# Seven-product (Strassen-Winograd) scheme for the first 512 contraction rows of the FFN gate and up projections

A Trainium2 kernel in Tile, reviewed for correctness before it was run.

## The reference

~~~python
import math
import jax
import jax.numpy as jnp
from jax import lax
import numpy as np
D_MODEL = 2048
BATCH = 1
SEQ = 256
DEPTH = 1
CHUNK = 64
PLE_DIM = 256
MIX_WIDTH = D_MODEL
SSM_WIDTH = MIX_WIDTH // 2
SSM_GROUP = 16
SSM_GROUPS = SSM_WIDTH // SSM_GROUP
SSM_STATE = 64
SB_WIDTH = MIX_WIDTH - SSM_WIDTH
SB_HEAD_DIM = 128
SB_HEADS = SB_WIDTH // SB_HEAD_DIM
Q_BLOCK = 128
D_FF = ((8 * D_MODEL // 3 + 255) // 256) * 256
EPS = 1e-6
DT_MIN = 1e-3
DT_MAX = 1e-1
LAMBDA_RE_MAX = -1e-4
kernel_name = "hybrid_s5_stickbreaking_macaron_layer"
def rms_norm(x, gain):
    xf = x.astype(jnp.float32)
    y = xf * lax.rsqrt(jnp.mean(xf * xf, axis=-1, keepdims=True) + EPS)
    return (y * gain.astype(jnp.float32)).astype(x.dtype)
def swiglu(h, w_gate, w_up, w_down):
    return (jax.nn.silu(h @ w_gate) * (h @ w_up)) @ w_down
def _ssm_combine(left, right):
    a_l, b_l = left
    a_r, b_r = right
    return a_l * a_r, a_r * b_l + b_r
def s5_mixer(u, lam_re, lam_im, b_re, b_im, c_re, c_im, log_dt, d_skip, w_glu, b_glu):
    bsz, seq, _ = u.shape
    f32 = jnp.float32
    lam = lax.complex(jnp.minimum(lam_re.astype(f32), LAMBDA_RE_MAX), lam_im.astype(f32))
    dt = jnp.exp(log_dt.astype(f32))[:, None]
    lam_bar = jnp.exp(lam * dt)
    b_bar = ((lam_bar - 1.0) / lam)[:, :, None] * lax.complex(b_re.astype(f32), b_im.astype(f32))
    c = lax.complex(c_re.astype(f32), c_im.astype(f32))
    d = d_skip.astype(f32).reshape(SSM_GROUPS, SSM_GROUP)
    n_chunks = seq // CHUNK
    u_c = u.astype(f32).reshape(bsz, n_chunks, CHUNK, SSM_GROUPS, SSM_GROUP).transpose(1, 0, 2, 3, 4)
    a_chunk = jnp.broadcast_to(lam_bar, (bsz, CHUNK, SSM_GROUPS, SSM_STATE))
    def step(state, u_k):
        bu = jnp.einsum("bcgh,gph->bcgp", u_k, b_bar)
        a_cum, s_in = lax.associative_scan(_ssm_combine, (a_chunk, bu), axis=1)
        s = s_in + a_cum * state[:, None]
        y = jnp.real(jnp.einsum("bcgp,ghp->bcgh", s, c)) + d * u_k
        return s[:, -1], y
    state0 = jnp.zeros((bsz, SSM_GROUPS, SSM_STATE), jnp.complex64)
    _, y = lax.scan(step, state0, u_c)
    y = y.transpose(1, 0, 2, 3, 4).reshape(bsz, seq, SSM_WIDTH)
    z = jax.nn.gelu(y)
    out = z * jax.nn.sigmoid(z @ w_glu.astype(f32) + b_glu.astype(f32))
    return out.astype(u.dtype)
def stick_breaking_attention(q, k, v):
    f32 = jnp.float32
    seq = q.shape[2]
    scale = SB_HEAD_DIM ** -0.5
    qf, kf, vf = q.astype(f32), k.astype(f32), v.astype(f32)
    outs = []
    for blk in range(seq // Q_BLOCK):
        q0 = blk * Q_BLOCK
        k_end = q0 + Q_BLOCK
        z = jnp.einsum("bhqd,bhkd->bhqk", qf[:, :, q0:k_end], kf[:, :, :k_end]) * scale
        q_pos = q0 + jnp.arange(Q_BLOCK)[:, None]
        k_pos = jnp.arange(k_end)[None, :]
        before = k_pos < q_pos
        log_keep = jnp.where(before, jax.nn.log_sigmoid(-z), 0.0)
        log_pass = lax.cumsum(log_keep, axis=3, reverse=True) - log_keep
        w = jnp.where(before, jnp.exp(jax.nn.log_sigmoid(z) + log_pass), 0.0)
        outs.append(jnp.einsum("bhqk,bhkd->bhqd", w, vf[:, :, :k_end]))
    return jnp.concatenate(outs, axis=2).astype(q.dtype)
def setup_inputs(seed: int = 0) -> dict:
    key = jax.random.key(seed)
    ks = iter(jax.random.split(key, 40))
    D, F = D_MODEL, D_FF
    G, H, P = SSM_GROUPS, SSM_GROUP, SSM_STATE
    def nrm(shape, scale):
        return scale * jax.random.normal(next(ks), shape, jnp.float32)
    def gain(n):
        return 1.0 + nrm((DEPTH, n), 0.02)
    n_idx = jnp.arange(P, dtype=jnp.float32)
    return {
        "x": nrm((BATCH, SEQ, D), 1.0),
        "p": nrm((DEPTH, BATCH, SEQ, PLE_DIM), 1.0),
        "ffn1_norm": gain(D),
        "ffn1_w_gate": nrm((DEPTH, D, F), D ** -0.5),
        "ffn1_w_up": nrm((DEPTH, D, F), D ** -0.5),
        "ffn1_w_down": nrm((DEPTH, F, D), F ** -0.5),
        "mix_norm": gain(D),
        "w_in": nrm((DEPTH, D, SSM_WIDTH + 3 * SB_WIDTH), D ** -0.5),
        "ssm_lambda_re": -0.5 + nrm((DEPTH, G, P), 0.01),
        "ssm_lambda_im": math.pi * jnp.broadcast_to(n_idx, (DEPTH, G, P)) + nrm((DEPTH, G, P), 0.01),
        "ssm_b_re": nrm((DEPTH, G, P, H), (2 * H) ** -0.5),
        "ssm_b_im": nrm((DEPTH, G, P, H), (2 * H) ** -0.5),
        "ssm_c_re": nrm((DEPTH, G, H, P), (2 * P) ** -0.5),
        "ssm_c_im": nrm((DEPTH, G, H, P), (2 * P) ** -0.5),
        "ssm_log_dt": jax.random.uniform(next(ks), (DEPTH, G), jnp.float32, math.log(DT_MIN), math.log(DT_MAX)),
        "ssm_d": nrm((DEPTH, SSM_WIDTH), 1.0),
        "ssm_w_glu": nrm((DEPTH, SSM_WIDTH, SSM_WIDTH), SSM_WIDTH ** -0.5),
        "ssm_b_glu": nrm((DEPTH, SSM_WIDTH), 0.01),
        "q_norm": gain(SB_HEAD_DIM),
        "k_norm": gain(SB_HEAD_DIM),
        "out_norm_ssm": gain(SSM_WIDTH),
        "out_norm_sb": gain(SB_WIDTH),
        "w_out": nrm((DEPTH, MIX_WIDTH, D), MIX_WIDTH ** -0.5),
        "ffn2_norm": gain(D),
        "ffn2_w_gate": nrm((DEPTH, D, F), D ** -0.5),
        "ffn2_w_up": nrm((DEPTH, D, F), D ** -0.5),
        "ffn2_w_down": nrm((DEPTH, F, D), F ** -0.5),
        "ple_norm": gain(D),
        "w_ple_gate": nrm((DEPTH, D, D), D ** -0.5),
        "w_ple_proj": nrm((DEPTH, PLE_DIM, D), PLE_DIM ** -0.5),
        "ple_post_norm": gain(D),
    }
def reference(x, p, ffn1_norm, ffn1_w_gate, ffn1_w_up, ffn1_w_down, mix_norm, w_in,
              ssm_lambda_re, ssm_lambda_im, ssm_b_re, ssm_b_im, ssm_c_re, ssm_c_im,
              ssm_log_dt, ssm_d, ssm_w_glu, ssm_b_glu, q_norm, k_norm,
              out_norm_ssm, out_norm_sb, w_out, ffn2_norm, ffn2_w_gate, ffn2_w_up,
              ffn2_w_down, ple_norm, w_ple_gate, w_ple_proj, ple_post_norm):
    bsz, seq, _ = x.shape
    for i in range(DEPTH):
        x = x + 0.5 * swiglu(rms_norm(x, ffn1_norm[i]), ffn1_w_gate[i], ffn1_w_up[i], ffn1_w_down[i])
        h = rms_norm(x, mix_norm[i])
        proj = h @ w_in[i]
        u = proj[..., :SSM_WIDTH]
        q = proj[..., SSM_WIDTH:SSM_WIDTH + SB_WIDTH].reshape(bsz, seq, SB_HEADS, SB_HEAD_DIM)
        k = proj[..., SSM_WIDTH + SB_WIDTH:SSM_WIDTH + 2 * SB_WIDTH].reshape(bsz, seq, SB_HEADS, SB_HEAD_DIM)
        v = proj[..., SSM_WIDTH + 2 * SB_WIDTH:].reshape(bsz, seq, SB_HEADS, SB_HEAD_DIM)
        y_ssm = s5_mixer(u, ssm_lambda_re[i], ssm_lambda_im[i], ssm_b_re[i], ssm_b_im[i],
                         ssm_c_re[i], ssm_c_im[i], ssm_log_dt[i], ssm_d[i], ssm_w_glu[i], ssm_b_glu[i])
        q = rms_norm(q, q_norm[i]).transpose(0, 2, 1, 3)
        k = rms_norm(k, k_norm[i]).transpose(0, 2, 1, 3)
        y_sb = stick_breaking_attention(q, k, v.transpose(0, 2, 1, 3))
        y_sb = y_sb.transpose(0, 2, 1, 3).reshape(bsz, seq, SB_WIDTH)
        mixed = jnp.concatenate([rms_norm(y_ssm, out_norm_ssm[i]), rms_norm(y_sb, out_norm_sb[i])], axis=-1)
        x = x + mixed @ w_out[i]
        x = x + 0.5 * swiglu(rms_norm(x, ffn2_norm[i]), ffn2_w_gate[i], ffn2_w_up[i], ffn2_w_down[i])
        gate = jax.nn.sigmoid(rms_norm(x, ple_norm[i]) @ w_ple_gate[i])
        e = (p[i] @ w_ple_proj[i]) * gate
        x = x + rms_norm(e, ple_post_norm[i])
    return x
_drawn_inputs = setup_inputs
def setup_inputs(seed=0):
    import zlib
    import numpy as np
    out = dict(_drawn_inputs(seed))
    spreads = {}
    factors = {'ffn1_norm': 7.188,
     'mix_norm': 4.053,
     'ssm_lambda_re': 200.0,
     'ssm_b_re': 3.282,
     'ssm_b_im': 3.354,
     'ssm_c_re': 3.289,
     'ssm_c_im': 3.296,
     'ssm_b_glu': 64.0,
     'q_norm': 8.0,
     'k_norm': 8.0,
     'out_norm_ssm': 58.72,
     'out_norm_sb': 51.536,
     'ffn2_norm': 24.95,
     'ple_norm': 64.0,
     'ple_post_norm': 200.0}
    for name, (base, spread) in spreads.items():
        noise = np.random.default_rng([zlib.crc32(name.encode()), seed]).standard_normal(out[name].shape)
        drawn = base * np.exp(spread * noise) if base else spread * noise
        out[name] = jnp.asarray(drawn.astype(out[name].dtype))
    for name, factor in factors.items():
        out[name] = (out[name] * factor).astype(out[name].dtype)
    return out
~~~

## The kernel before

This version passed the check below.

Parts that the change does not touch are left out, as marked.

~~~python
import math
from contextlib import ExitStack
import concourse.bass as bass
import concourse.tile as tile
from concourse import mybir
from concourse._compat import with_exitstack
from concourse.masks import make_identity
F32 = mybir.dt.float32
F32R = mybir.dt.float32r
I32 = mybir.dt.int32
AF = mybir.ActivationFunctionType
ALU = mybir.AluOpType
AX = mybir.AxisListType
P = 128
EPS = 1e-6
LAMBDA_RE_MAX = -1e-4
MAGIC = 12582912.0
LOG2E = 1.4426950408889634
LN2_HI = 0.693359375
LN2_LO = -2.12194440e-4
PI2_HI = 6.28125
PI2_MID = 0.0019350051879882812
PI2_LO = 2.0 * math.pi - PI2_HI - PI2_MID
NB = 512
SL = 4
COLUMNS = ["ffn1_norm", "mix_norm", "ffn2_norm", "ple_norm", "out_norm_ssm", "out_norm_sb", "ssm_b_glu", "ssm_d",
           "q_norm", "k_norm"]
@with_exitstack
def layer_kernel(ctx: ExitStack, tc: tile.TileContext, a: dict, shapes: dict, out: bass.AP):
    nc = tc.nc
    _, T, D = shapes["x"]
    F = shapes["ffn1_w_gate"][2]
    SW = shapes["ssm_d"][1]
    NG, NP = shapes["ssm_lambda_re"][1:]
    HC = shapes["ssm_b_re"][3]
    DH = shapes["q_norm"][1]
    NH = (shapes["w_in"][2] - SW) // 3 // DH
    PD = shapes["p"][3]
    TT = T // P
    ND = D // NB
    KD = D // P
    NF = F // NB
    NR = NG // 2
    NC = T // SL
    assert TT == 2 and NP == 64 and HC == 16 and DH == P and NC == 64 and SW == NH * DH
    cpool = ctx.enter_context(tc.tile_pool(name="const", bufs=1))
    xpool = ctx.enter_context(tc.tile_pool(name="xres", bufs=1))
    wp = ctx.enter_context(tc.tile_pool(name="wts", bufs=4))
    actp = ctx.enter_context(tc.tile_pool(name="act", bufs=1))
    comp = ctx.enter_context(tc.tile_pool(name="com", bufs=1))
    smp = ctx.enter_context(tc.tile_pool(name="small", bufs=10))
    dramp = ctx.enter_context(tc.tile_pool(name="scratch", bufs=1, space=bass.MemoryType.DRAM))
    accp = ctx.enter_context(tc.tile_pool(name="acc", bufs=4, space=bass.MemoryType.PSUM))
    auxp = ctx.enter_context(tc.tile_pool(name="aux", bufs=2, space=bass.MemoryType.PSUM))
    count = [0]
    def uid(s):
        count[0] += 1
        return f"{s}_{count[0]}"
    def get(pool, tag, width=1024, bufs=1):
        return pool.tile([P, width], F32, tag=tag, name=uid(tag), bufs=bufs)
    def com(tag):
        return get(comp, tag, *{"sg": (1024, 1), "h": (1024, 2), "sq": (NB, 1), "mid": (2048, 1)}[tag])
    def phase(name):
        return tc.tile_pool(name=name, bufs=1, reuse_waits="tile")
    def aux(s="aux"):
        return auxp.tile([P, 1024], F32, tag="aux", name=uid(s))
    def acc(s="acc"):
        return accp.tile([P, NB], F32, tag="acc", name=uid(s))
    def small(n=8):
        return smp.tile([P, 8], F32, tag="sm", name=uid("sm"))[:, :n]
    def halves(kind):
        return [
            actp.tile([P, 4, T], F32R, tag=kind + s, name=uid(kind + s), bufs={"n": 4, "h": 2}[kind])
# ... lines 74 to 76 left out
    def start(g):
        beside.append(g)
        return g
    def step():
        for g in list(beside):
            if next(g, beside) is beside:
                beside.remove(g)
    def finish(g):
        for _ in g:
            pass
    def put_off(steps, fn, *args):
        def g():
            for _ in range(steps):
                yield
            fn(*args)
        return start(g())
    def pin(ins):
        return tc.keep_in_program_order(ins)
    ident = cpool.tile([P, P], F32, name="ident")
    make_identity(nc, ident)
    ones = cpool.tile([P, P], F32, name="ones")
    nc.gpsimd.memset(ones, 1.0)
    late_r, ident_r, tri_r, all_r = (cpool.tile([P, P], F32R, name=s + "_r") for s in ("late", "ident", "tri", "all"))
    def make_masks():
        u = com("h")[:, :P]
        nc.sync.dma_start(u, a["not_ahead"])
        nc.scalar.activation(tri_r, u, AF.Copy, scale=-1.0)
        nc.scalar.activation(late_r, u, AF.Copy, scale=-(2.0 ** 100))
        nc.scalar.copy(ident_r, ident)
        nc.scalar.activation(all_r, ones, AF.Copy, scale=-1.0)
    xt = [[xpool.tile([P, NB], F32, name=f"x_{t}_{n}") for n in range(ND)] for t in range(TT)]
    def load_x(n):
        for t in range(TT):
            nc.sync.dma_start(xt[t][n], a["x"][0, t * P : (t + 1) * P, n * NB : (n + 1) * NB])
    def load_turned(n):
        turned = com("h" if n != 2 else "sg")
        (nc.scalar if n == 1 else nc.sync).dma_start(
            turned, a["turned"][:, NCOL + 4 * n * T : NCOL + (4 * n + 4) * T]
        )
        return turned
    widths = [KD] * 4 + [NH] * 4 + [1] * 2
    NCOL = sum(widths)
    gains = cpool.tile([P, NCOL + T], F32, name="gains")
    nc.scalar.dma_start(gains, a["turned"][:, : NCOL + T])
    def col(name, k, n=1):
        c0 = sum(widths[: COLUMNS.index(name)])
        return gains[:, c0 + k : c0 + k + n]
    def split(hi, lo, src, scale=None, pinned=False):
        if scale is None:
            copy = nc.scalar.copy(hi, src)
            if pinned:
                pin(copy)
            nc.vector.tensor_tensor(out=lo, in0=src, in1=hi.bitcast(F32), op=ALU.subtract)
        else:
            split_each(hi.unsqueeze(1), lo.unsqueeze(1), src.unsqueeze(1), [scale])
    def split_each(hi, lo, src, scales):
        for j, scale in enumerate(scales):
            nc.scalar.activation(hi[:, j, :], src[:, j, :], AF.Copy, scale=scale)
        for j, scale in enumerate(scales):
            nc.vector.scalar_tensor_tensor(
                out=lo[:, j, :], in0=src[:, j, :], scalar=scale, in1=hi[:, j, :].bitcast(F32),
                op0=ALU.mult, op1=ALU.subtract,
            )
    def rsqrt_mean(ss, n, width):
# ... lines 141 to 150 left out
        return r
    def turn_blocks(mid, src, t, k0, nk):
        nc.vector.transpose(
            mid[:, :, t, :, k0 : k0 + nk].rearrange("p q b f -> p f q b"),
            src.rearrange("p (f q b) -> p f q b", f=nk, q=4),
        )
    def turn_quarters(out, mid, steps):
        def g():
            for _ in range(steps):
                yield
            for i in range(4):
                for q in range(4):
                    nc.sync.dma_start(
                        out[32 * q : 32 * q + 32, :, 32 * i : 32 * i + 32, :], mid[32 * i : 32 * i + 32, q]
                    )
                yield
        return start(g())
    def warm_up(n):
        ps = aux()
        for _ in range(n):
            pin(nc.tensor.matmul(ps[:, :P], lhsT=ones, rhs=ones, start=True, stop=True))
    def first_quarters(w, xn):
        rest = com("h")
        raws = [wp.tile([P, 4, NB], F32, tag="raw", name=uid("raw"), bufs=3) for _ in range(2)]
        src = [w[i * NB : (i + 1) * NB, :NB].rearrange("(j p) n -> p j n", p=P) for i in range(2)]
        for j in range(2):
            nc.sync.dma_start(raws[0][:, j, :], src[0][:, j, :])
        nc.scalar.dma_start(rest[:, : 3 * T], a["turned"][:, NCOL + T : NCOL + 4 * T])
        nc.sync.dma_start(raws[0][:, 2:, :], src[0][:, 2:, :])
        second = xn.laid(1)
        for j in range(0, 4, 2):
            nc.sync.dma_start(raws[1][:, j : j + 2, :], src[1][:, j : j + 2, :])
        part = halves("n")
        parts = [[wp.tile([P, 2, NB], F32R, tag=s, name=uid(s)) for s in ("whi", "wlo")] for _ in range(2)]
        for j in range(4):
            xj = rest[:, (j - 1) * T : j * T] if j else gains[:, NCOL:]
            xhi, xlo = (u[:, j, :] for u in part)
            whi, wlo = (u[:, j % 2, :] for u in parts[j // 2])
            gain = col(xn.gain, j)
            if j:
                pin(nc.scalar.activation(xhi, xj, AF.Copy, scale=gain))
            else:
                pin(nc.vector.tensor_scalar(xhi, xj, gain, None, op0=ALU.mult))
            pin(nc.scalar.copy(whi, raws[0][:, j, :]))
            pin(nc.vector.scalar_tensor_tensor(
                out=xlo, in0=xj, scalar=gain, in1=xhi.bitcast(F32), op0=ALU.mult, op1=ALU.subtract
            ))
            pin(nc.vector.tensor_tensor(out=wlo, in0=raws[0][:, j, :], in1=whi.bitcast(F32), op=ALU.subtract))
        xn.parts[0] = part
        xn.parted(1, second.rearrange("p (j s) -> p j s", j=4))
        return [(h, *parts[h]) for h in range(2)], weight_split(raws[1], 4)
    def weight_split(raw, nk, own=None):
        for h in range(nk // 2):
            if own:
                hi, lo = (own.tile([P, 2, NB], F32R, name=uid(s)) for s in ("whi", "wlo"))
            else:
                hi, lo = (wp.tile([P, 2, NB], F32R, tag=s, name=uid(s)) for s in ("whi", "wlo"))
            split(hi, lo, raw[:, 2 * h : 2 * h + 2, :])
            yield h, hi, lo
    def weight_halves(w, k0, nk, n0, own=None):
        raw = wp.tile([P, 4, NB], F32, tag="raw", name=uid("raw"), bufs=3)
        src = w[k0 * P : (k0 + nk) * P, n0 : n0 + NB].rearrange("(j p) n -> p j n", p=P)
        nc.sync.dma_start(raw[:, :nk, :], src)
        return weight_split(raw, nk, own)
    def gemm_half(ps, half, ts, start, stop, cols=slice(0, NB)):
        (ahi, alo), (h, hi, lo) = half
        for j in range(2):
            for t in ts:
                lh = ahi[:, 2 * h + j, t * P : (t + 1) * P]
                ll = alo[:, 2 * h + j, t * P : (t + 1) * P]
                nc.tensor.matmul(ps[t], lhsT=lh, rhs=hi[:, j, cols], start=start and j == 0, stop=False)
                nc.tensor.matmul(ps[t], lhsT=ll, rhs=hi[:, j, cols], start=False, stop=False)
        for j in range(2):
            for t in ts:
                lh = ahi[:, 2 * h + j, t * P : (t + 1) * P]
                nc.tensor.matmul(ps[t], lhsT=lh, rhs=lo[:, j, cols], start=False, stop=stop and j == 1)
    def gemm_block(act, w, n0, nkt, first=()):
        ps = [acc(), acc()]
        for k0 in range(0, nkt, 4):
            part = act(k0 // 4)
            quarter = first[k0 // 4] if k0 // 4 < len(first) else weight_halves(w, k0, min(4, nkt - k0), n0)
            for half in list(quarter):
                k = k0 + 2 * half[0]
                gemm_half(ps, (part, half), range(TT), k == 0, k + 2 == nkt)
                if first and half[0] == 0 and k0 + 4 < nkt:
                    act(k0 // 4 + 1)
                step()
        return ps
    def gemm_resident(act, w, n0, nkt, own, own_k, parts=1):
        halves = []
        for k0 in range(0, nkt, 4):
            part = act(k0 // 4)
            for half in weight_halves(w, k0, min(4, nkt - k0), n0, own=own if k0 < own_k else None):
                halves.append((part, half))
        for t in range(TT):
            n = parts if t == TT - 1 else 1
            for c in range(n):
                ps = acc()[:, : NB // n]
                for i, half in enumerate(halves):
                    gemm_half({t: ps}, half, (t,), i == 0, i == len(halves) - 1, slice(c * NB // n, (c + 1) * NB // n))
                yield ps
    class Normed:
        def __init__(self, gain, laid=None, kinds="nnnn", late=1):
            self.early = ND - late
            self.kinds = kinds
            self.gain = gain
            self.laid = laid
            self.parts = {}
            self.ss = [small(ND) for _ in range(TT)]
            self.r = None
        def block(self, n):
            if self.laid:
                ps = self.laid(n)
            elif n < self.early:
                mid = com("mid")[:, :1024].rearrange("p (q t b f) -> p q t b f", q=4, t=TT, b=32)
                out = com("h")
                for t in range(TT):
                    turn_blocks(mid, xt[t][n], t, 0, 4)
                turn_quarters(out.rearrange("p (t s f) -> p t s f", t=TT, f=4), mid, 6)
                put_off(11, self.parted, n, out.rearrange("p (s f) -> p f s", f=4))
                put_off(1, self.squares, n)
                return
            else:
                ps = aux()
                for t in range(TT):
                    for j in range(4):
                        pin(nc.tensor.transpose(
                            ps[:, j * T + t * P : j * T + (t + 1) * P], xt[t][n][:, j * P : (j + 1) * P], ident
                        ))
            self.parted(n, ps.rearrange("p (j s) -> p j s", j=4))
            if not self.laid:
                put_off(1, self.squares, n)
        def parted(self, n, turned):
            hi, lo = halves(self.kinds[n])
            split_each(hi, lo, turned, [col(self.gain, 4 * n + j) for j in range(4)])
            self.parts[n] = (hi, lo)
        def squares(self, n):
            for t in range(TT):
                pin(nc.scalar.activation(com("sq"), xt[t][n], AF.Square, accum_out=self.ss[t][:, n : n + 1]))
            if n == ND - 1:
                s = small(TT)
                for t in range(TT):
                    nc.vector.tensor_reduce(out=s[:, t : t + 1], in_=self.ss[t], axis=AX.X, op=ALU.add)
                self.r = rsqrt_mean(s, D, TT)
        def __call__(self, k):
            if k not in self.parts:
                self.block(k)
            return self.parts[k]
        def rs(self, t):
            return self.r[:, t : t + 1]
    def ffn(i, xn, nxt, bg=None):
        wg, wu, wd = (a[f"ffn{i}_w_{s}"][0] for s in ("gate", "up", "down"))
        hT = []
        pools = ExitStack()
        early = 6 if bg else NF
        hp = pools.enter_context(phase(f"h{i}"))
        side = ExitStack()
        prep = bg(side) if bg else None
        mids = {}
        def turned(hp, f, hh):
            pair, n_pair = f // 2, min(2, NF - f // 2 * 2) * 4
            if f % 2 == 0:
                mids[pair] = com("mid")[:, : 128 * TT * n_pair].rearrange(
                    "p (q t b f) -> p q t b f", q=4, t=TT, b=32
                )
            for t in range(TT):
                turn_blocks(mids[pair], hh[:, t * NB : (t + 1) * NB], t, f % 2 * 4, 4)
            if f % 2 or f == NF - 1:
                hf = get(hp, f"hT{pair}", T * n_pair)
                turn_quarters(hf.rearrange("p (t s f) -> p t s f", t=TT, f=n_pair), mids[pair], 8)
                hT.append(hf.rearrange("p (s f) -> p f s", f=n_pair))
        for f in range(NF):
            if prep and f == min(early, NF - 1):
                finish(prep)
                side.close()
                prep = None
                hp = pools.enter_context(phase(f"h{i}b"))
            def gate():
                for t in range(TT):
                    nc.scalar.activation(sg[:, t * NB : (t + 1) * NB], pg[t], AF.Silu, scale=xn.rs(t))
            first = ()
            if f == 0 and bg:
                warm_up(10)
                first = first_quarters(wg, xn)
            pg = gemm_block(xn, wg, f * NB, KD, first)
            sg = com("sg")
            if f == 0 and bg:
                for n in range(ND):
                    put_off(n, load_x, n)
                    put_off(n + 2, xn.squares, n)
                put_off(6, gate)
            else:
                gate()
            pu = gemm_block(xn, wu, f * NB, KD)
            if prep and f == 0:
                start(prep)
            hh = com("h")
            for t in range(TT):
                nc.vector.scalar_tensor_tensor(
                    out=hh[:, t * NB : (t + 1) * NB], in0=pu[t], scalar=xn.rs(t),
                    in1=sg[:, t * NB : (t + 1) * NB], op0=ALU.mult, op1=ALU.mult,
                )
            put_off(2, turned, hp, f, hh)
        def act(k):
            hi, lo = halves("h")
            split(hi, lo, hT[k // 2][:, k % 2 * 4 : k % 2 * 4 + 4, :])
            return hi, lo
        for n in range(ND):
            ps = gemm_block(act, wd, n * NB, F // P)
            for t in range(TT):
                nc.vector.scalar_tensor_tensor(
                    out=xt[t][n], in0=ps[t], scalar=0.5, in1=xt[t][n], op0=ALU.mult, op1=ALU.add
                )
            put_off(2, nxt.block, n)
        pools.close()
    NQ = NR // 8
    scr = {
        name: [dramp.tile([P, 1024], F32, name=f"scr_{name}_{q}") for q in range(NQ)]
        for name in ("m1r", "m1i", "cpr", "cpi", "m3", "rot")
    }
    rho4 = cpool.tile([P, NR], F32, name="rho4")
    def s5_prep(pools):
        make_masks()
        yield
        base = pools.enter_context(phase("prep"))
        V, tt, ts, stt = nc.vector, nc.vector.tensor_tensor, nc.vector.tensor_scalar, nc.vector.scalar_tensor_tensor
        scratch = get(base, "s5s", 20 * NR)
        used = [0]
        def s():
            used[0] += 1
            return scratch[:, (used[0] - 1) * NR : used[0] * NR]
        par = get(base, "par", 3 * NR)
        nc.scalar.dma_start(par, a["ssm_par"])
        yield
        lr, li, ldt = (par[:, i * NR : (i + 1) * NR] for i in range(3))
        t0, t1, t2 = s(), s(), s()
        ti = base.tile([P, NR], I32, name="s5i")
        def exp(o, x):
            ts(t0, x, LOG2E, MAGIC, op0=ALU.mult, op1=ALU.add)
            ts(t0, t0, MAGIC, None, op0=ALU.subtract)
            ts(t0, t0, -127.0, 127.0, op0=ALU.max, op1=ALU.min)
            stt(out=t1, in0=t0, scalar=-LN2_HI, in1=x, op0=ALU.mult, op1=ALU.add)
            stt(out=t1, in0=t0, scalar=-LN2_LO, in1=t1, op0=ALU.mult, op1=ALU.add)
            ts(t1, t1, -88.0, 88.0, op0=ALU.max, op1=ALU.min)
            ts(t2, t1, 1.0 / 5040.0, None, op0=ALU.mult)
            for c in (1.0 / 720.0, 1.0 / 120.0, 1.0 / 24.0, 1.0 / 6.0, 0.5, 1.0):
                stt(out=t2, in0=t2, scalar=c, in1=t1, op0=ALU.add, op1=ALU.mult)
            ts(t2, t2, 1.0, None, op0=ALU.add)
            ts(ti, t0, 127.0, None, op0=ALU.add)
            ts(ti, ti, 23, None, op0=ALU.logical_shift_left)
            tt(out=o, in0=t2, in1=ti.bitcast(F32), op=ALU.mult)
        dt, er = s(), s()
        exp(dt, ldt)
        yield
        ts(lr, lr, LAMBDA_RE_MAX, None, op0=ALU.min)
        xr, th = s(), s()
        tt(out=xr, in0=lr, in1=dt, op=ALU.mult)
        tt(out=th, in0=li, in1=dt, op=ALU.mult)
        exp(er, xr)
        yield
        ts(t0, th, 1.0 / (2.0 * math.pi), MAGIC, op0=ALU.mult, op1=ALU.add)
        ts(t0, t0, MAGIC, None, op0=ALU.subtract)
        for c in (PI2_HI, PI2_MID, PI2_LO):
            stt(out=th, in0=t0, scalar=-c, in1=th, op0=ALU.mult, op1=ALU.add)
        ts(th, th, 3.1415925, -3.1415925, op0=ALU.min, op1=ALU.max)
        e1r, e1i = s(), s()
        nc.scalar.activation(e1i, th, AF.Sin)
        nc.scalar.activation(t1, th, AF.Sin, scale=0.5)
        tt(out=t1, in0=t1, in1=t1, op=ALU.mult)
        ts(e1r, t1, -2.0, 1.0, op0=ALU.mult, op1=ALU.add)
        lam_r, lam_i = s(), s()
        tt(out=lam_r, in0=er, in1=e1r, op=ALU.mult)
        tt(out=lam_i, in0=er, in1=e1i, op=ALU.mult)
        yield
        den, nr, qr, qi = s(), s(), s(), s()
        tt(out=den, in0=lr, in1=lr, op=ALU.mult)
        tt(out=t0, in0=li, in1=li, op=ALU.mult)
        tt(out=den, in0=den, in1=t0, op=ALU.add)
        V.reciprocal(den, den)
        ts(nr, lam_r, -1.0, None, op0=ALU.add)
        tt(out=t0, in0=nr, in1=lr, op=ALU.mult)
        tt(out=t1, in0=lam_i, in1=li, op=ALU.mult)
        tt(out=t0, in0=t0, in1=t1, op=ALU.add)
        tt(out=qr, in0=t0, in1=den, op=ALU.mult)
        tt(out=t0, in0=lam_i, in1=lr, op=ALU.mult)
        tt(out=t1, in0=nr, in1=li, op=ALU.mult)
        tt(out=t0, in0=t0, in1=t1, op=ALU.subtract)
        tt(out=qi, in0=t0, in1=den, op=ALU.mult)
        tt(out=t0, in0=er, in1=er, op=ALU.mult)
        tt(out=rho4, in0=t0, in1=t0, op=ALU.mult)
        yield
        def csquare(r, i):
            tt(out=t0, in0=r, in1=r, op=ALU.mult)
            tt(out=t1, in0=i, in1=i, op=ALU.mult)
            tt(out=t2, in0=r, in1=i, op=ALU.mult)
            tt(out=r, in0=t0, in1=t1, op=ALU.subtract)
            ts(i, t2, 2.0, None, op0=ALU.mult)
        def cmul(o, x, mr, mi, shape, conj=False):
            mrb, mib = (m.unsqueeze(2).to_broadcast(shape) for m in (mr, mi))
            n = shape[1] * shape[2]
            tmp = get(sub, "cm", cm, cm // 512)
            tv = [tmp[:, i * n : (i + 1) * n].rearrange("p (r h) -> p r h", r=shape[1]) for i in range(4)]
            for v, (u, m) in zip(tv, ((x[0], mrb), (x[1], mib), (x[1], mrb), (x[0], mib))):
                tt(out=v, in0=u, in1=m, op=ALU.mult)
            tt(out=o[0], in0=tv[0], in1=tv[1], op=ALU.add if conj else ALU.subtract)
            tt(out=o[1], in0=tv[2], in1=tv[3], op=ALU.subtract if conj else ALU.add)
        csquare(e1r, e1i)
        csquare(e1r, e1i)
# ... lines 459 to 461 left out
        for q in range(NQ):
            rot = get(sub, f"rot{q}")
            rv = [rot[:, i * 512 : (i + 1) * 512].rearrange("p (r c) -> p r c", c=NC) for i in range(2)]
            nc.gpsimd.memset(rv[0][:, :, 0:1], 1.0)
            nc.gpsimd.memset(rv[1][:, :, 0:1], 0.0)
            rots.append((rot, rv))
        k = 1
        while k < NC:
            for q in range(NQ):
                rv = rots[q][1]
                r8 = slice(8 * q, 8 * q + 8)
                cmul([v[:, :, k : 2 * k] for v in rv], [v[:, :, 0:k] for v in rv], e1r[:, r8], e1i[:, r8], [P, 8, k])
                for _ in range(2 if k == NC // 2 else 1 if k > 4 or q == NQ - 1 else 0):
                    yield
            csquare(e1r, e1i)
            k *= 2
        for q in range(NQ):
            nc.scalar.dma_start(scr["rot"][q], rots[q][0])
        subs.close()
        yield
        sub, cm = pools.enter_context(phase("diag")), 512
        vb = [get(sub, f"vb{i}") for i in range(2)]
        cb = [[get(sub, f"cb{i}{b}", 640) for b in range(2)] for i in range(2)]
        m3 = get(sub, "m3")
        for u in (*vb, *cb[0], *cb[1], m3):
            nc.gpsimd.memset(u, 0.0)
        dd = sub.tile([P, SW // P, 32], F32, name="dd")
        i32 = get(sub, "i32", 32)
        for q in range(4):
            V.tensor_copy(i32[32 * q : 32 * q + 32, :], ident[32 * q : 32 * q + 32, 32 * q : 32 * q + 32])
# ... lines 492 to 495 left out
        )
        ceq = get(sub, "ceq", 2 * (SL + 1) * P)
        part = [P, 8, HC]
        yield
        def view(u, k):
            return [u[:, (2 * k + i) * P : (2 * k + i + 1) * P].rearrange("p (r h) -> p r h", h=HC) for i in range(2)]
        for q in range(NQ):
            r8 = slice(8 * q, 8 * q + 8)
            dv = get(sub, "dv")
            nc.scalar.dma_start(dv[:, : 2 * P], a["ssm_b_laid"][:, q * 2 * P : (q + 1) * 2 * P])
            nc.scalar.dma_start(ceq[:, : 2 * P], a["ssm_c_laid"][:, q * 2 * P : (q + 1) * 2 * P])
            yield
            cmul(view(dv, SL - 1), view(dv, 0), qr[:, r8], qi[:, r8], part)
            for sidx in range(SL - 2, -1, -1):
                cmul(view(dv, sidx), view(dv, sidx + 1), lam_r[:, r8], lam_i[:, r8], part)
                if sidx % 2 == 0:
                    yield
            ts(ceq[:, P : 2 * P], ceq[:, P : 2 * P], -1.0, None, op0=ALU.mult)
            yield
            for k in range(SL):
                cmul(view(ceq, k + 1), view(ceq, k), lam_r[:, r8], lam_i[:, r8], part, conj=True)
                yield
            for i in range(2):
                vv = vb[i].rearrange("p (r s g h) -> p s r g h", r=8, s=SL, g=2)
                dvv = dv.rearrange("p (s i r h) -> p s i r h", s=SL, i=2, r=8)
                cev = ceq.rearrange("p (k i r h) -> p k i r h", k=SL + 1, i=2, r=8)
                for g in range(2):
                    sl = slice(64 * g, 64 * g + 64)
                    nc.scalar.copy(vv[sl, :, :, g, :], dvv[sl, :, i, :, :])
                    for b in range(2):
                        cv = cb[i][b].rearrange("p (r k g h) -> p k r g h", r=4, k=SL + 1, g=2)
                        nc.scalar.copy(cv[sl, :, :, g, :], cev[sl, :, i, 4 * b : 4 * b + 4, :])
            yield
            for i, n in enumerate(("m1r", "m1i")):
                ps = aux()
                for r in range(8):
                    nc.tensor.transpose(ps[:, r * P : (r + 1) * P], vb[i][:, r * P : (r + 1) * P], ident)
                m1 = get(sub, "m1")
                nc.scalar.copy(m1, ps)
                nc.scalar.dma_start(scr[n][q], m1)
                yield
            for i, n in enumerate(("cpr", "cpi")):
                for b in range(2):
                    nc.scalar.dma_start(
# ... lines 540 to 543 left out
            for b in range(2):
                for r in range(4):
                    for i in range(2):
                        nc.tensor.matmul(
                            ps[32 * r : 32 * r + 32, b * P : (b + 1) * P],
                            lhsT=vb[i][:, (4 * b + r) * P + 96 : (4 * b + r) * P + 128],
                            rhs=cb[i][b][:, r * 160 : r * 160 + 128],
                            start=i == 0, stop=i == 1,
                        )
                yield
            pv = ps[:, : 2 * P].rearrange("p (b c) -> p b c", b=2)
            tt(out=pv[:, :, 0:32], in0=pv[:, :, 0:32], in1=dd[:, 2 * q : 2 * q + 2, :], op=ALU.add)
            mv = m3.rearrange("p (b r c) -> p b r c", b=2, r=4)
            for r in range(4):
                for sidx in range(SL):
                    o = mv[32 * sidx : 32 * sidx + 32, :, r, 32 * sidx :]
                    i = pv[32 * r : 32 * r + 32, :, : P - 32 * sidx]
                    nc.scalar.copy(o, i)
            nc.scalar.dma_start(scr["m3"][q], m3)
            yield
    ua = [None, None]
    zt = [None, None]
    def u_block(pool, n, ps, xn):
        us = com("sg")
        for t in range(TT):
            nc.scalar.activation(us[:, t * NB : (t + 1) * NB], ps[t], AF.Copy, scale=xn.rs(t))
        put_off(1, u_turn, pool, n, us)
    def u_turn(pool, n, us):
        ua[n] = get(pool, f"ua{n}")
        for t in range(TT):
            nc.vector.transpose(
# ... lines 575 to 577 left out
    def s5_main(pool, zpool):
        tt = nc.vector.tensor_tensor
        ld = [{} for _ in range(NQ)]
        st = [None] * NQ
        zs = {}
        def load(q, names):
            for n in names:
                ld[q][n] = get(pool, n, bufs=2 if n == "rot" else 1)
                nc.sync.dma_start(ld[q][n], scr[n][q])
        def decays(q):
            ld[q]["dec"] = get(pool, "dec")
            dvw = ld[q]["dec"].rearrange("p (i r c) -> p i r c", i=2, c=NC)
            for i in range(2):
# ... lines 591 to 594 left out
        def states(q):
            u = ua[q // 2][:, (q % 2) * 512 : (q % 2) * 512 + 512]
            ps = aux()
            for i, n in enumerate(("m1r", "m1i")):
                for r in range(8):
                    for h in range(2):
                        pin(nc.tensor.matmul(
                            ps[64 * h : 64 * h + 64, i * 512 + r * NC : i * 512 + (r + 1) * NC],
                            lhsT=ld[q][n][:, r * P + 64 * h : r * P + 64 * h + 64],
                            rhs=u[:, r * NC : (r + 1) * NC], start=True, stop=True,
                        ))
            st[q] = u, ps
# ... lines 607 to 610 left out
        def forth(q):
            u, ps = st[q]
            ta, tb = (get(pool, "rt", bufs=3) for _ in range(2))
            tt(out=both(ta), in0=both(ps), in1=turns(q, 0), op=ALU.mult)
            tt(out=both(tb), in0=both(ps), in1=turns(q, 1), op=ALU.mult)
            st[q] = u, ta, tb
        def scan(q):
            u, ta, tb = st[q]
            tt(out=ta[:, :512], in0=ta[:, :512], in1=tb[:, 512:], op=ALU.add)
            tt(out=ta[:, 512:], in0=ta[:, 512:], in1=tb[:, :512], op=ALU.subtract)
            g = get(pool, "rt", bufs=3)
            nc.vector.tensor_tensor_scan(
                out=g, data0=ld[q]["dec"], data1=ta, initial=0.0, op0=ALU.mult, op1=ALU.add
            )
            st[q] = u, g
        def back(q):
            u, g = st[q]
            tc_, td, pr = (get(pool, "rt", bufs=3) for _ in range(3))
            tt(out=both(tc_), in0=both(g), in1=turns(q, 0), op=ALU.mult)
            tt(out=both(td), in0=both(g), in1=turns(q, 1), op=ALU.mult)
            v = [w.rearrange("p (i r c) -> p i r c", i=2, c=NC) for w in (tc_, td, pr)]
            nc.vector.memset(v[2][:, :, :, 0:1], 0.0)
            for i, op in ((0, ALU.subtract), (1, ALU.add)):
                tt(
                    out=v[2][:, i, :, 1:], in0=v[0][:, i, :, : NC - 1], in1=v[1][:, 1 - i, :, : NC - 1], op=op,
                )
            st[q] = u, pr
        def outputs(q):
            u, pr = st[q]
            yp = aux()
            for r in range(8):
                for h in range(2):
                    o = yp[64 * h : 64 * h + 64, r * NC : (r + 1) * NC]
                    cs = slice(r * P + 64 * h, r * P + 64 * h + 64)
                    rs = slice(r * NC, (r + 1) * NC)
                    pin(nc.tensor.matmul(o, lhsT=ld[q]["m3"][:, cs], rhs=u[:, rs], start=True, stop=False))
# ... lines 647 to 680 left out
    HB = NB // DH
    def qk_block(pool, dst, n, ps, xn, scale):
        qs, sq = com("sg"), com("h")
        for t in range(TT):
# ... lines 685 to 693 left out
        put_off(4, qk_turn, pool, dst, n, qs, scale)
    def qk_turn(pool, dst, n, qs, scale):
        pt = aux()
        for t in range(TT):
# ... lines 698 to 701 left out
        put_off(1, qk_scale, pool, dst, n, pt, scale)
    def qk_scale(pool, dst, n, pt, scale):
        dst[n] = get(pool, f"{'q' if dst is qT else 'k'}{n}")
        nc.scalar.activation(dst[n], pt, AF.Copy, scale=scale)
    def attn_scores(pool, begins):
        W = NB + 2 * P
        st = {}
        def diag(u):
# ... lines 710 to 712 left out
            )
        def scores(hp):
            n, h0 = hp // 2, (hp % 2) * 2
            ps = aux()
# ... lines 717 to 731 left out
            st[hp] = ps
        def exps(hp):
            ps, sp = st[hp], get(pool, "sp", W, 2)
            pin(nc.scalar.activation(sp, ps[:, :W], AF.Abs))
            pin(nc.scalar.activation(sp, sp, AF.Exp, scale=-1.0))
            st[hp] = ps, sp
        def logs(hp):
            ps, sp = st[hp]
            pin(nc.scalar.activation(sp, sp, AF.Ln, bias=1.0))
            nc.vector.scalar_tensor_tensor(out=sp, in0=ps[:, :W], scalar=0.0, in1=sp, op0=ALU.max, op1=ALU.add)
        def parts(hp):
            ps, sp = st[hp]
            hi = pool.tile([P, W], F32R, tag="sph", name=uid("sph"), bufs=2)
            lo = pool.tile([P, W], F32R, tag="spl", name=uid("spl"), bufs=2)
            split(hi, lo, sp)
            st[hp] = ps, (hi, lo)
        def passes(hp):
            ps, both = st[hp]
            for u in both:
# ... lines 751 to 759 left out
                ))
        def weights(hp):
            sbp[hp] = get(pool, f"w{hp}", W)
            nc.scalar.activation(sbp[hp], st[hp][0][:, :W], AF.Exp)
# ... lines 764 to 766 left out
    def rms(steps, sq_acc, n):
        res = []
        def sums():
            ps = aux()
            for t in range(TT):
# ... lines 772 to 778 left out
        return res
    def add_square(pool, total, src, first):
        if first:
            nc.scalar.activation(total, src, AF.Square)
# ... lines 783 to 907 left out
    pT = [fin.tile([P, PD // P, T], F32R, name=f"pT{i}") for i in range(2)]
# ... lines 909 to 915 left out
    def ple(n, t, gate, proj):
# ... lines 917 to 921 left out
        )
    def sigmoid(sg, t, ps):
        nc.scalar.activation(sg[:, t * NB : (t + 1) * NB], ps, AF.Sigmoid, scale=npl.rs(t))
    for n in range(ND - 1):
# ... lines 926 to 951 left out
    W = NB // 2
# ... lines 953 to 976 left out
    diag = fin.tile([P, P], F32, name="diag")
# ... lines 978 to 986 left out
_INS = ["x", "not_ahead", "ffn1_w_gate", "ffn1_w_up", "ffn1_w_down", "w_in", "ssm_w_glu", "w_out", "ffn2_w_gate", "ffn2_w_up",
# ... lines 988 to 992 left out
def laid_out(inputs):
    import numpy as np
    a = {n: np.asarray(v) for n, v in inputs.items()}
    def turned(v):
        return v.T.reshape(-1, P, v.shape[0]).transpose(1, 0, 2).reshape(P, -1)
    def pairs(v):
# ... lines 999 to 1017 left out
def kernel(**inputs):
# ... lines 1019 to 1024 left out
    for name in _INS:
        arr = _np.ascontiguousarray(laid[name] if name in laid else inputs[name])
        arrays[f"in_{name}"] = arr
        args[name] = nc.dram_tensor(f"in_{name}", arr.shape, mybir.dt.from_np(arr.dtype), kind="ExternalInput").ap()
    out = nc.dram_tensor("out_x", inputs["x"].shape, F32, kind="ExternalOutput").ap()
# ... lines 1030 to 1036 left out
~~~

## The change

The change cuts TensorE work in both FFNs. For the first four k-tiles it treats the two token tiles and the gate/up weight blocks as a 2x2 block matrix product, and computes it with seven half-size products instead of eight. The activation sums are built once per FFN in `quarter_sums`. The weight differences are built one column block ahead by a background generator, `fetch`, and the remaining twelve k-tiles accumulate on top in the same PSUM banks, except for the up value of token tile 1 (`z`), which gets a bank of its own. Spare slots of the activation pool hold three of the weight differences (`t1`, `t2`, `t4`) and the partial products `o6` and `o7`, to save SBUF.

~~~diff
--- before.py
+++ after.py
@@ -211,20 +211,50 @@
         raw = wp.tile([P, 4, NB], F32, tag="raw", name=uid("raw"), bufs=3)
         src = w[k0 * P : (k0 + nk) * P, n0 : n0 + NB].rearrange("(j p) n -> p j n", p=P)
         nc.sync.dma_start(raw[:, :nk, :], src)
         return weight_split(raw, nk, own)
-    def gemm_half(ps, half, ts, start, stop, cols=slice(0, NB)):
+    def gemm_half(ps, half, ts, start, stop, cols=slice(0, NB), **kw):
         (ahi, alo), (h, hi, lo) = half
+        starts = (ts if start else ()) if isinstance(start, bool) else start
         for j in range(2):
             for t in ts:
                 lh = ahi[:, 2 * h + j, t * P : (t + 1) * P]
                 ll = alo[:, 2 * h + j, t * P : (t + 1) * P]
-                nc.tensor.matmul(ps[t], lhsT=lh, rhs=hi[:, j, cols], start=start and j == 0, stop=False)
-                nc.tensor.matmul(ps[t], lhsT=ll, rhs=hi[:, j, cols], start=False, stop=False)
+                nc.tensor.matmul(ps[t], lhsT=lh, rhs=hi[:, j, cols], start=t in starts and j == 0, stop=False, **kw)
+                nc.tensor.matmul(ps[t], lhsT=ll, rhs=hi[:, j, cols], start=False, stop=False, **kw)
         for j in range(2):
             for t in ts:
                 lh = ahi[:, 2 * h + j, t * P : (t + 1) * P]
-                nc.tensor.matmul(ps[t], lhsT=lh, rhs=lo[:, j, cols], start=False, stop=stop and j == 1)
+                nc.tensor.matmul(ps[t], lhsT=lh, rhs=lo[:, j, cols], start=False, stop=stop and j == 1, **kw)
+    def product(ps, a, src, start):
+        (ahi, alo), hi, lo = a, *(wp.tile([P, 2, NB], F32R, tag=s, name=uid(s)) for s in ("whi", "wlo"))
+        split(hi, lo, src)
+        def run():
+            for j in range(2):
+                for i, l in enumerate((ahi, alo)):
+                    nc.tensor.matmul(
+                        ps, lhsT=l[:, j], rhs=hi[:, j], start=start and i + j == 0, stop=False, skip_group_check=True
+                    )
+            for j in range(2):
+                nc.tensor.matmul(ps, lhsT=ahi[:, j], rhs=lo[:, j], start=False, stop=j == 1, skip_group_check=True)
+        return run
+    def quarter_sums(pool, part):
+        hi, lo = part
+        full, s = (com("h").rearrange("p (j t) -> p j t", t=T), com("h").rearrange("p (i j t) -> p i j t", i=4, j=2))
+        nc.vector.tensor_tensor(out=full, in0=hi.bitcast(F32), in1=lo.bitcast(F32), op=ALU.add)
+        a11, a12, a21 = (full[:, 2 * k : 2 * k + 2, t * P : (t + 1) * P] for t, k in ((0, 0), (0, 1), (1, 0)))
+        a22 = full[:, 2:, P:]
+        for o, x, y, op in (
+            (0, a21, a22, ALU.add), (1, s[:, 0], a11, ALU.subtract), (2, a11, a21, ALU.subtract),
+            (3, a12, s[:, 1], ALU.subtract),
+        ):
+            nc.vector.tensor_tensor(out=s[:, o], in0=x, in1=y, op=op)
+        shi, slo = (pool.tile([P, 4, 2, P], F32R, name=uid(n)) for n in ("shi", "slo"))
+        split(shi, slo, s)
+        quarters = [
+            tuple(u[:, 2 * k : 2 * k + 2, t * P : (t + 1) * P] for u in part) for t, k in ((0, 0), (0, 1), (1, 1))
+        ]
+        return quarters, [(shi[:, i], slo[:, i]) for i in range(4)]
     def gemm_block(act, w, n0, nkt, first=()):
         ps = [acc(), acc()]
         for k0 in range(0, nkt, 4):
             part = act(k0 // 4)
@@ -318,14 +348,92 @@
             if f % 2 or f == NF - 1:
                 hf = get(hp, f"hT{pair}", T * n_pair)
                 turn_quarters(hf.rearrange("p (t s f) -> p t s f", t=TT, f=n_pair), mids[pair], 8)
                 hT.append(hf.rearrange("p (s f) -> p f s", f=n_pair))
+        first_pair = (early if bg else 0) + 1
+        spare = "h" if bg else "n"
+        left, right = [], {}
+        def fetch(f):
+            def g():
+                dg, du = (
+                    get(hp, s, 4 * NB).rearrange("p (j n) -> p j n", j=4) for s in ("dg", "du")
+                )
+                for d, w in ((dg, wg), (du, wu)):
+                    nc.sync.dma_start(d, w[:NB, f * NB : (f + 1) * NB].rearrange("(j p) n -> p j n", p=P))
+                b11, b21, b12, b22 = dg[:, :2], dg[:, 2:], du[:, :2], du[:, 2:]
+                t1, t2, t4, kept = (
+                    actp.tile([P, 1024], F32, tag=spare + s, name=uid("t"), bufs={"n": 4, "h": 2}[spare])
+                    for s in ("hi", "lo", "hi", "lo")
+                )
+                t1, t2, t4 = (t.rearrange("p (j n) -> p j n", j=2) for t in (t1, t2, t4))
+                right[f] = b11, b21, b22, t1, t2, b12, t4, kept
+                for _ in range(6):
+                    yield
+                for o, x, y in ((t1, b12, b11), (t2, b22, t1), (b12, b22, b12), (t4, b21, t2)):
+                    nc.vector.tensor_tensor(out=o, in0=x, in1=y, op=ALU.subtract)
+                    yield
+            start(g())
+        def rest(ps, w, f, starts):
+            for k0 in range(4, KD, 4):
+                part = xn(k0 // 4)
+                for half in list(weight_halves(w, k0, 4, f * NB)):
+                    k = k0 + 2 * half[0]
+                    gemm_half(
+                        ps, (part, half), range(TT), starts if k == 4 else False, k + 2 == KD, skip_group_check=True
+                    )
+                    step()
+        def pair(f, prefetch):
+            (a11, a12, a22), (s1, s2, s3, s4) = left[0]
+            b11, b21, b22, t1, t2, t3, t4, kept = right.pop(f)
+            x, a, y = acc(), acc(), acc()
+            o6, o7 = kept[:, :NB], kept[:, NB:]
+            o1, o5 = get(hp, "o1", NB), get(hp, "o5", NB)
+            todo = [
+                (x, s2, t2, o6), (a, a11, b11, o1), (y, s1, t1, o5), (x, s3, t3, o7), (a, a12, b21, None),
+                (y, s4, b22, None), (x, a22, t4, None),
+            ]
+            runs = []
+            for i, (ps, l, r, o) in enumerate(todo):
+                while len(runs) < min(i + 3, len(todo)):
+                    n = len(runs)
+                    runs.append(product(*todo[n][:3], todo[n][3] is not None and n != 3))
+                runs[i]()
+                if o is not None:
+                    nc.scalar.copy(o, ps)
+                if i % 2 or i == 6:
+                    step()
+            if prefetch:
+                fetch(f + 1)
+            def sums():
+                nc.vector.tensor_tensor(out=o6, in0=o6, in1=o1, op=ALU.add)
+                nc.vector.tensor_tensor(out=o7, in0=o7, in1=o1, op=ALU.add)
+                nc.vector.tensor_tensor(out=o7, in0=o7, in1=o5, op=ALU.add)
+            put_off(3, sums)
+            rest([a, x], wg, f, ())
+            sg = com("sg")
+            nc.scalar.activation(sg[:, :NB], a, AF.Silu, scale=xn.rs(0))
+            nc.vector.tensor_tensor(out=sg[:, NB:], in0=x, in1=o1, op=ALU.add)
+            nc.scalar.activation(sg[:, NB:], sg[:, NB:], AF.Silu, scale=xn.rs(1))
+            z = acc()
+            rest([y, z], wu, f, (1,))
+            hh = com("h")
+            for ps, o in ((y, o6), (z, o7)):
+                nc.vector.tensor_tensor(out=o, in0=ps, in1=o, op=ALU.add)
+            for t, o in enumerate((o6, o7)):
+                sl = slice(t * NB, (t + 1) * NB)
+                nc.vector.scalar_tensor_tensor(
+                    out=hh[:, sl], in0=o, scalar=xn.rs(t), in1=sg[:, sl], op0=ALU.mult, op1=ALU.mult
+                )
+            put_off(2, turned, hp, f, hh)
         for f in range(NF):
             if prep and f == min(early, NF - 1):
                 finish(prep)
                 side.close()
                 prep = None
                 hp = pools.enter_context(phase(f"h{i}b"))
+            if f >= first_pair:
+                pair(f, f + 1 < NF)
+                continue
             def gate():
                 for t in range(TT):
                     nc.scalar.activation(sg[:, t * NB : (t + 1) * NB], pg[t], AF.Silu, scale=xn.rs(t))
             first = ()
@@ -340,8 +448,11 @@
                     put_off(n + 2, xn.squares, n)
                 put_off(6, gate)
             else:
                 gate()
+            if f + 1 == first_pair:
+                left.append(quarter_sums(hp, xn(0)))
+                fetch(f + 1)
             pu = gemm_block(xn, wu, f * NB, KD)
             if prep and f == 0:
                 start(prep)
             hh = com("h")
~~~

## The check

The check is the build for the chip, then a run in the instruction-level simulator with its race detector on. The run must end, and the outputs must be finite and agree with the reference within bounds. The ways it can end:

A. it passes
B. a data race: two accesses to the same memory (SBUF, PSUM or DRAM) that nothing orders, a PSUM bank conflict among them
C. a semaphore race: a wait that different increments can meet, or an increment or clear that is not ordered with a wait and can change what the wait sees
D. deadlock or hang: instructions wait on each other for ever, whether the build finds the cycle, the simulator stops, or the run times out
E. NaN or inf turns up in an output or on the way
F. wrong values: finite, but they differ from the reference by more than the check allows
G. a read of memory that was never written or still holds another tile's data, or an access out of bounds
H. the build refuses the kernel: no space, an operand or instruction that the hardware rules do not allow, or a check of the builder such as low-precision accumulation
I. the chip stops the program with an error

## The review, before the run

**Algebra.** With S1=A21+A22, S2=S1−A11, S3=A11−A21, S4=A12−S2, T1=B12−B11, T2=B22−T1, T3=B22−B12 and t4=B21−T2, the scheme is Winograd's.
- Bank `a` gets P1+P2, `x` gets P6+P7+A22·t4, and `y` gets P5+P3.
- `o1` is added to `x`, `o6`=P6+P1 to `y`, and `o7`=P6+P7+P1+P5 to `z`. All four outputs are right if every operand holds its intended value.

**Start flags.** `todo[n][3] is not None and n != 3` starts products 0, 1 and 2 only. `rest(..., ())` starts nothing, and `(1,)` starts only `z`. Per the Trainium skill's PSUM page, a matmul without the start flag adds where the written bit is set and the stop flag has no effect. Accumulating after a mid-group read is therefore sound. The `nc.scalar.copy(o, ps)` reads are ordered by Tile.

**Order of the background work (least trusted).** `fetch` emits its four subtractions from `step()`. Its first `next` allocates and issues the DMAs, and six yields follow. T1 is therefore emitted on step 7, T2 on step 8, the in-place `b12 = b22 - b12` (T3) on step 9, and t4 on step 10.

- Steady state: `fetch(f + 1)` is called after the product loop, and the two `rest` calls give 6+6=12 steps. All four subtractions are emitted before the next `pair`. Safe.
- First pair: `fetch(f + 1)` is called between `gate()` and `pu = gemm_block(xn, wu, f * NB, KD)`. That block steps once per half: 16/4 quarters times 2 is 8 steps. Only T1 and T2 exist when `pair` begins, and nothing in between steps.
- In `pair`, i=0 splits products 0 to 2 (t2, b11, t1), with no step after it. At i=1, `while len(runs) < min(i + 3, len(todo))` calls `product` for entry 3, which splits `t3`. The `step()` that emits the T3 subtraction comes only at the end of i=1.
- `t3` is the `b12` view of `du`. It has been loaded, so the read is legal, but it still holds raw B12. Tile keeps the emission order of conflicting accesses, so it makes the later in-place write wait for this read (WAR). No race appears and the value is stale.
- t4 is emitted at the end of i=3, before its split at i=4, so it is correct.

P7 thus becomes S3·B12 instead of S3·(B22−B12) for f=7 in FFN 1 and f=1 in FFN 2. The error is S3·(2·B12−B22) over K=256. Its spread is about sqrt(256·2·5)≈51 units against sqrt(2048)≈45 for the correct output. It enters `x` and `o7`, so gate and up of tokens 128–255 are wrong over 512 of 5632 hidden columns. The result is finite and far from any rounding bound.

**Slots.** `whi`/`wlo` have 4 bufs. Split n is emitted at i=n−2, after run n−4, so the reuse is safe. `acc` has 4 bufs for x, a, y, z, and all are read before the next pair. `com("h")` is taken twice in `quarter_sums`; the previous `hh` was turned on the third step of the gate block. For `spare`, t1/t4 and t2/kept use two slots per tag, and `kept` is rewritten only after `hh` reads it. FFN 2 needs two free "n" slots, which depends on a `kinds` argument not shown.

**Steps for `mid`.** A pair takes 4+6+6=16 steps, as the old block did, so the single `mid` buffer keeps its spacing. `sums` is emitted on the fourth step of the first `rest`, before its results are used.

**SBUF.** The long-lived pools take about 147 KiB. `hT` (44 KiB) plus the new dg, du, o1, o5, shi and slo (28 KiB) bring it to about 219 KiB. That is under the 224 KiB that the skill's SBUF page gives as active, but over 208 KiB. The old prep phase already adds up to about 212 KiB, so the scratch carveout is apparently reduced here. Some risk remains.

**Dtypes and numerics.** All matmul operands of the new code are F32R tiles. Winograd growth over a quarter of K costs a small factor and is acceptable.

Chances: A 4%, B 1%, C 1%, D 3%, E 1%, F 83%, G 1%, H 5%, I 1%.

Forecast: F.

## The result

The version gave wrong values.

~~~text
output 0 (1, 256, 2048): relative error 7.342e-01 (under 2e-2 is asked for); farthest at (0, 237, 43): 1441.6640625 for -244.70364379882812
~~~

## The repair

A later version passed the same check. Against the failing version:

~~~diff
--- before.py
+++ after.py
@@ -346,33 +346,33 @@
             for t in range(TT):
                 turn_blocks(mids[pair], hh[:, t * NB : (t + 1) * NB], t, f % 2 * 4, 4)
             if f % 2 or f == NF - 1:
                 hf = get(hp, f"hT{pair}", T * n_pair)
                 turn_quarters(hf.rearrange("p (t s f) -> p t s f", t=TT, f=n_pair), mids[pair], 8)
                 hT.append(hf.rearrange("p (s f) -> p f s", f=n_pair))
         first_pair = (early if bg else 0) + 1
         spare = "h" if bg else "n"
         left, right = [], {}
-        def fetch(f):
+        def fetch(f, steps=6):
             def g():
                 dg, du = (
                     get(hp, s, 4 * NB).rearrange("p (j n) -> p j n", j=4) for s in ("dg", "du")
                 )
                 for d, w in ((dg, wg), (du, wu)):
                     nc.sync.dma_start(d, w[:NB, f * NB : (f + 1) * NB].rearrange("(j p) n -> p j n", p=P))
                 b11, b21, b12, b22 = dg[:, :2], dg[:, 2:], du[:, :2], du[:, 2:]
                 t1, t2, t4, kept = (
                     actp.tile([P, 1024], F32, tag=spare + s, name=uid("t"), bufs={"n": 4, "h": 2}[spare])
                     for s in ("hi", "lo", "hi", "lo")
                 )
                 t1, t2, t4 = (t.rearrange("p (j n) -> p j n", j=2) for t in (t1, t2, t4))
                 right[f] = b11, b21, b22, t1, t2, b12, t4, kept
-                for _ in range(6):
+                for _ in range(steps):
                     yield
                 for o, x, y in ((t1, b12, b11), (t2, b22, t1), (b12, b22, b12), (t4, b21, t2)):
                     nc.vector.tensor_tensor(out=o, in0=x, in1=y, op=ALU.subtract)
                     yield
             start(g())
         def rest(ps, w, f, starts):
             for k0 in range(4, KD, 4):
                 part = xn(k0 // 4)
                 for half in list(weight_halves(w, k0, 4, f * NB)):
@@ -445,19 +445,19 @@
             if f == 0 and bg:
                 for n in range(ND):
                     put_off(n, load_x, n)
                     put_off(n + 2, xn.squares, n)
                 put_off(6, gate)
             else:
                 gate()
             if f + 1 == first_pair:
                 left.append(quarter_sums(hp, xn(0)))
-                fetch(f + 1)
+                fetch(f + 1, 3)
             pu = gemm_block(xn, wu, f * NB, KD)
             if prep and f == 0:
                 start(prep)
             hh = com("h")
             for t in range(TT):
                 nc.vector.scalar_tensor_tensor(
                     out=hh[:, t * NB : (t + 1) * NB], in0=pu[t], scalar=xn.rs(t),
                     in1=sg[:, t * NB : (t + 1) * NB], op0=ALU.mult, op1=ALU.mult,
                 )
~~~

## Which parts matter

Each of these was run through the same check:

- only the part of the repair at lines 355 to 355 (from `def fetch(f):`) of the failing version: gave wrong values, as before
- the repair without its part at lines 369 to 369 (from `for _ in range(6):`) of the failing version: gave wrong values, as before
- the repair without its part at lines 454 to 454 (from `fetch(f + 1)`) of the failing version: gave wrong values, as before

## Why

**The fault.** `fetch` is a background generator, and each call of `step()` advances it once. `start` only appends it to `beside`, so its first advance comes with the next `step()`. That advance allocates the tiles, issues the two DMAs, sets `right[f]` and stops at the first `yield` of `for _ in range(6):`. Advances 2 to 6 use up the other five yields. The subtractions follow one per advance: t1 on 7, t2 on 8, the in-place `(b12, b22, b12)` that makes t3 on 9, and t4 on 10.

For the first pair of each FFN, `fetch(f + 1)` stands just before `pu = gemm_block(xn, wu, f * NB, KD)`. With KD = 16 that block calls `step()` 4 × 2 = 8 times, so only t1 and t2 have been emitted when `pair` begins.

In `pair`, `while len(runs) < min(i + 3, len(todo)):` works ahead of the products. At i = 0 it builds entries 0 to 2, and `if i % 2 or i == 6:` gives no step. At i = 1 it builds entry 3, whose `split(hi, lo, src)` reads t3. Advance 9 comes only at the end of i = 1, so the split is emitted before the subtraction. t4 is emitted at the end of i = 3 and split at i = 4, in time.

t3 is the `b12` view of `du`, which the DMA has already filled, so the read is legal. Tile follows emission order for these two conflicting accesses and makes the later in-place write wait for the read. Hence there is no race and no unwritten read, only a raw weight block in place of a difference.

**The arithmetic.** P7, entry 3 of `todo`, becomes S3·B12 instead of S3·(B22 − B12), an error of S3·(2·B12 − B22). It reaches `x` (gate) and, through `o7`, the up value of token tile 1. In relative units its spread is about sqrt(256·2·5) ≈ 51, against sqrt(2048) ≈ 45 for the right value. It strikes column block f = 7 in the FFN with `bg` and f = 1 in the other. The SSM and the attention look only backward, so tokens 0 to 127 should stay right. The reported farthest element, token 237, lies in the second tile as expected.

Later pairs are safe. Their fetch is started before two `rest` calls, which give 6 + 6 = 12 steps against the 10 needed.

**The repair.** With `fetch(f + 1, 3)` and `for _ in range(steps):`, t1 to t4 fall on advances 4, 5, 6 and 7. All come within the 8 steps of the up block, so t3 is subtracted before its split. This cures the wrong value, since the operand is now the intended one.

All three edited lines work as one:
- The signature alone keeps the default 6 and still failed.
- Leaving out the `range(steps)` edit makes the argument idle, and that failed too.
- Leaving out the argument at the call keeps 6, and that failed too.

No line of the repair is unrelated.

The cure is still a count: nothing checks that the generator has finished before `right.pop(f)`. Draining it with `finish` at the head of `pair`, for which `fetch` would have to hand back its generator, would remove the dependence (not run).

**Not settled.** No run prints P7 or the hidden values. The exact path from this error to 7.342e-01, through the mixer, the second FFN and the steep sigmoid gate behind `ple_norm`, was not traced.

## On a chip

The same wrong operand would be expected on a chip. The order of the split and the subtraction is fixed when the code emits them, and the synchronisation then enforces that wrong order faithfully. This rests on the code, not on a run on hardware.

## The review in hindsight

The review was right in both letter and cause. The deciding step was numbering the advances of `fetch` (7, 8, 9, 10) and setting them against the 8 steps of the block before the first `pair`. It then placed the split of entry 3 against the `step()` at the end of i = 1. It also checked the steady state separately with its 12 steps, which confined the fault to the first pair. Its observation that `t3` is a view of loaded `du` explained why the result would be a stale value and not a race or an unwritten read.

The repair changes only the number of yields for that first fetch, as this account requires. The SBUF sum was left open as a risk, and the build accepted the layout. No real flaw shows in the step that decided the forecast.

## What to carry to other kernels

When operands are prepared by a generator that advances once per step, number its advances and compare them with the steps available before each consumer. Do this separately for the first trip, whose start point may differ from the steady state. Where the framework orders accesses as they are emitted, an in-place update emitted after its reader waits for that reader and raises no race, so in a run the fault shows in the values. Look-ahead code that prepares operands some iterations early moves the deadline earlier, and the count must be taken there.
